# A change to a kernel

A Trainium2 kernel in raw Bass. Each change is traced through the code before it is run; then its result is given, and at the end why.

## The inputs

From the reference program:

~~~python
D_MODEL = 1024
BATCH = 1
SEQ = 256
DEPTH = 2
MIX_WIDTH = D_MODEL
GDN_HEADS = 4
GDN_HEAD_DIM = 128
GDN_WIDTH = GDN_HEADS * GDN_HEAD_DIM
GDN_CONV = 4
GDN_CHUNK = 64
NSA_HEADS = 8
NSA_KV_HEADS = 2
NSA_HEAD_DIM = 64
NSA_WIDTH = NSA_HEADS * NSA_HEAD_DIM
NSA_KV_WIDTH = NSA_KV_HEADS * NSA_HEAD_DIM
CMP_LEN = 32
CMP_STRIDE = 16
CMP_HIDDEN = 2 * NSA_HEAD_DIM
SEL_BLOCK = 64
N_SELECT = 16
WINDOW = 512
Q_BLOCK = 128
ROPE_THETA = 500000.0
ROT_DIM = NSA_HEAD_DIM // 4
D_FF = 2816
N_ADA = 9
NORM_EPS = 1e-6
IN_SIZES = (3 * GDN_WIDTH, GDN_WIDTH, GDN_HEADS, GDN_HEADS,
            NSA_WIDTH, NSA_KV_WIDTH, NSA_KV_WIDTH, NSA_KV_WIDTH,
            NSA_KV_WIDTH, NSA_KV_WIDTH, NSA_KV_WIDTH, 3 * NSA_HEADS)
IN_WIDTH = sum(IN_SIZES)
N_MIXERS = 2
N_META = 16
BLOCK = 128
EPS = 1e-6
NEG_INF = -1e30
FOX_HEADS = 16
FOX_HEAD_DIM = D_MODEL // FOX_HEADS
FOX_IN = 3 * D_MODEL + FOX_HEADS
FOX_FORGET_BIAS = 2.0
HG_HEADS = 8
HG_KEY_DIM = 128
N_GROUPS = 4
TOP_K = 2
def setup_inputs(seed=0):
    out = dict(first_inputs(seed))
    for name, value in second_inputs(seed + 1).items():
        if name != "x":
            out[name + "_2"] = value
    return out
def setup_inputs(seed=0):
    import zlib
    import numpy as np
    out = dict(_drawn_inputs(seed))
    spreads = {}
    factors = {'norm_g': 2.789,
     'gdn_norm_g': 5.031,
     'cmp_pe_k': 4.696,
     'nsa_norm_g': 4.081,
     'fox_norm_2': 3.613,
     'fox_b_f_2': 2.75,
     'fox_q_norm_2': 4.021,
     'fox_k_norm_2': 7.068,
     'hg_norm_2': 3.996,
     'hg_b_f_2': 64.0,
     'hg_lb_logits_2': 2.976,
     'hg_o_norm_2': 14.468,
     'moe_b_grp_2': 23.765,
     'moe_b_rt_2': 16.221,
     'moe_norm_2': 6.003}
    for name, (base, spread) in spreads.items():
        noise = np.random.default_rng([zlib.crc32(name.encode()), seed]).standard_normal(out[name].shape)
        drawn = base * np.exp(spread * noise) if base else spread * noise
        out[name] = jnp.asarray(drawn.astype(out[name].dtype))
    for name, factor in factors.items():
        out[name] = (out[name] * factor).astype(out[name].dtype)
    return out
~~~

## The kernel

This version passes the check below. Parts that the changes do not touch are left out, as marked.

~~~python
from contextlib import ExitStack
import numpy as np
import concourse.bass as bass
from concourse import mybir
P = 128
D = 1024
KC = D // P
T1 = 256
META = 16
T2 = T1 + META
DEPTH = 2
NADA = 9 * D // P
# ... lines 13 to 15 left out
NE = 32
W = 64
SLOTS = 2 * T2
# ... lines 19 to 24 left out
RING = 8
COLS = 256
# ... lines 27 to 38 left out
def layout(items):
    at, out = 0, {}
    for name, width in items:
        out[name] = (at, width)
        at += width
# ... lines 44 to 50 stand in the diff
                    ("moe_g", 2 * KC), ("a_log", DEPTH * GH), ("dt", DEPTH * GH), ("moe_b", DEPTH * 36),
                    ("fox_bf_row", FOXH), ("w2k", DEPTH * 64), ("w2v", DEPTH * 64), ("pek", DEPTH * 16),
                    ("pev", DEPTH * 16), ("wf", KC * FOXH), ("wr", DEPTH * KC * 36)])
def stage_list():
    out = [("ada", 0, 0, ADA_PART)]
    for l in range(DEPTH):
        out += [("ffn", l, 0), ("mix", l), ("ffn", l, 1)]
# ... lines 58 to 85 stand in the diff
            out += [("foxin", s, "pe") for s in range(12)] + [("foxout", s, "pe") for s in range(4)]
        elif st[0] == "hg":
            out += [("hgin", s, "pe") for s in range(16)] + [("hgout", s, "pe") for s in range(4)]
        elif st[0] == "moe":
            steps = [(e, h) for e in range(NE) for h in range(2)]
            out += [("egate", st[1], *steps[0], "pe"), ("eup", st[1], *steps[0], "pe")]
            for s in range(len(steps)):
                if s + 1 < len(steps):
                    out += [("egate", st[1], *steps[s + 1], "pe"), ("eup", st[1], *steps[s + 1], "pe")]
# ... lines 95 to 105 stand in the diff
            out.append(("up_done", count["up_done"] + 2))
            continue
        if s[0] in ("up", "eup"):
            name, n = "up_done", 2
# ... lines 110 to 116 stand in the diff
        out.append((name, count[name]))
# ... lines 118 to 121 left out
def stage_jobs(st):
    out = []
    if st[0] == "mix":
        out += [("qkv", c, c // 2, c % 2 * P, "act") for c in range(12)]
        out += [("z", c, 6 + c // 2, c % 2 * P, "act") for c in range(4)]
        out += [("nq", c, 8 + c // 2, c % 2 * P, "act") for c in range(4)]
        out += [("nk", 0, 10, 0, "act"), ("vc", 0, 10, P, "act")]
        for i, slab in ((1, 11), (2, 12)):
            out += [("nk", i, slab, 0, "act")] + [("vtok", (i - 1, t), slab, P, "dve") for t in range(2)]
        out += [("gba", t, 13, 0, "dve") for t in range(2)]
        out += [("cmp", c, 14 + c, 0, "act") for c in range(2)]
        out += [("out", c, 16 + c // 2, c % 2 * P, "dve") for c in range(KC)]
    elif st[0] == "fox":
        out += [("fq", c, c // 2, c % 2 * P, "dve") for c in range(2 * KC)]
        out += [("fv", (i, t), 8 + i, 0, "act") for i in range(4) for t in range(3)]
        out += [("out", c, 12 + c // 2, c % 2 * P, "dve") for c in range(KC)]
    elif st[0] == "hg":
        out += [("hq", c, c // 2, c % 2 * P, "act") for c in range(2 * KC)]
        out += [("hv", (i, t), 8 + i, 0, "act") for i in range(4) for t in range(3)]
        out += [("hgate", c, 12 + c // 2, c % 2 * P, "act") for c in range(KC)]
        out += [("out", c, 16 + c // 2, c % 2 * P, "dve") for c in range(KC)]
    return out
def job_table(stages):
    jobs, read, n = [], [], {"act": 0, "dve": 0}
    for st in stages:
# ... lines 147 to 151 left out
def x_written(stages):
    out, steps, jobs, dve_jobs, h = [("x_in", 32)], 0, 0, 0, 0
    for st in stages:
        h += KC if st[0] != "ada" else 0
        if st[0] in ("ffn", "moe"):
            steps += FFN_STEPS if st[0] == "ffn" else 2 * NE
            out.append(("y_added", KC * steps))
        elif st[0] in ("mix", "fox", "hg"):
# ... lines 160 to 223 left out
def const_pack():
# ... lines 225 to 235 left out
    lev = [((q // (2 * s) == k // (2 * s)) & (q % (2 * s) >= s) & (k % (2 * s) < s)).astype(float)
           for s in (2 ** i for i in range(LEVELS))]
    out["lev"] = np.concatenate(lev, axis=1)
    out["levT"] = np.concatenate([m.T for m in lev], axis=1)
    out["cneg"] = np.concatenate([np.where(16 * np.arange(NCMP)[None] + 31 <= t0 + q, 0.0, NEG) for t0, _ in KT1], axis=1)
    d = r % 64
# ... lines 242 to 247 stand in the diff
    plan = slab_plan(stages)
    slabs = np.zeros((len(plan), P, SLAB), np.float32)
    for i, s in enumerate(plan):
# ... lines 251 to 258 left out
class Marks:
    def __init__(self, noted=None):
        self.noted = noted
        self.seen = {}
    def put(self, engine, key):
        seen = self.seen.setdefault(engine, {})
        assert key not in seen, key
        seen[key] = len(seen) + 1
    def value(self, engine, key):
        return self.noted[engine][key] if self.noted else 1
def build(nc, ap, stages, marks):
    plan = slab_plan(stages)
    free = releases(plan)
    with ExitStack() as ctx:
        sb = lambda name, shape, dt=F32: ctx.enter_context(nc.sbuf_tensor(name, shape, dt))
# ... lines 274 to 289 left out
        cond = sb("cond", [P, KC])
        rstd = sb("rstd", [P, T2])
        acc = sb("acc", [P, 4, COLS])
        arena, arena_parts = twice("arena", [P, 21640])
        ps = ctx.enter_context(nc.psum_tensor("ps", [P, 8, 512], F32))
        col = lambda name, i=0, n=1: vec[:, VEC[name][0] + i:VEC[name][0] + i + n]
        cst = lambda name, i=0, n=P: const[:, CONST[name][0] + i:CONST[name][0] + i + n]
        ident, ones, upper = cst("ident"), cst("ones"), cst("upper")
        eps = cst("eps", 0, 1)
        def view(at, *shape, whole=arena):
# ... lines 300 to 302 left out
                return v
# ... lines 304 to 311 stand in the diff
            *(f"{n}{l}" for l in range(2) for n in ("gb_in", "gb_ps", "gb_ready", "gated", "xe_ready",
                                                    "sparse_pe", "sparse_act", "sparse_dve")))}
        slot_loaded = [sem(f"slot{i}_loaded") for i in range(RING)]
        def slab_here(eng, i):
            eng.wait_ge(slot_loaded[i % RING], 16 * (i // RING + 1))
        def slab_view(i, k=KC):
            return ring[:, i % RING, :].rearrange("p (k n) -> p k n", k=k)
# ... lines 319 to 322 left out
        block = ctx.enter_context(nc.Block())
        @block.sync
        def _(sp):
            sp.dma_start(vec[:], ap["vec"]).then_inc(s["consts"], 16)
            sp.dma_start(const[:], ap["const"]).then_inc(s["consts"], 16)
            sp.dma_start(x[:, :, META:T2], ap["xT"].rearrange("p (k n) -> p k n", k=KC)).then_inc(s["x_in"], 16)
            sp.dma_start(x[:, :, 0:META], ap["metaT"].rearrange("p (k n) -> p k n", k=KC)).then_inc(s["x_in"], 16)
            sp.dma_start(arena[:, 0:T1].bitcast(I32), ap["pos"]).then_inc(s["pos_in"], 16)
            def load(i):
                if i >= RING:
                    name, value = free[i - RING]
                    sp.wait_ge(s[name], value)
                w = slab_width(plan[i])
                sp.dma_start(ring[:, i % RING, 0:w], ap["slabs"][i, :, 0:w]).then_inc(slot_loaded[i % RING], 16)
            at, t = 0, 0
            for st in stages:
                if st[0] != "moe":
                    n = len(slab_plan([st]))
                    for i in range(at, at + n):
                        load(i)
                    at += n
                    t += FFN_STEPS if st[0] == "ffn" else 0
                    continue
                total, body = 3 * 2 * NE, 24
                trips = (total - 10) // body
                for i in range(at, at + 10):
                    load(i)
                with sp.Fori(0, trips) as it:
                    for k in range(body):
                        slot = (at + 10 + k) % RING
                        step, r = divmod(k, 3)
                        if r < 2:
                            sp.wait_ge(s["up_done"], it * 16 + 2 * (t + step + 2))
                        else:
                            sp.wait_ge(s["y_done"], it * (8 * KC) + KC * (t + step + 1))
                        src = ap["slabs"][bass.ds(it * body + (at + 10 + k), 1)].rearrange("o p c -> (o p) c")
                        sp.dma_start(ring[:, slot, :], src).then_inc(slot_loaded[slot], 16)
                for i in range(at + 10 + body * trips, at + total):
                    load(i)
                at += total
                t += 2 * NE
            name, value = x_written(stages)[-1]
            sp.wait_ge(s[name], value)
            sp.dma_start(ap["outT"].rearrange("p (k n) -> p k n", k=KC), x[:, :, META:T2]).then_inc(s["out_done"], 16)
            sp.wait_ge(s["out_done"], 16)
        def stepper(engine, l=None):
            eng = {"pe": nc.tensor, "act": nc.scalar, "dve": nc.vector}[engine]
# ... lines 370 to 373 left out
            def await_(other, *key):
                eng.wait_ge(s[name(other)], marks.value(name(other), key))
# ... lines 376 to 381 left out
        UU, PPP, LO = 0, 1024, 2048
        KCMP, HC, VCMP, CB = SMALL + 264, 11108, 11168, 11296
        VB, KBE, KD, DECT, LL, QE, TT, OT, NW, STATE, VN = (11300, 12324, 13348, 14372, 15396, 16420, 17444, 18468,
# ... lines 385 to 391 left out
        for st_ in stages:
            job_at.append(job_at[-1] + len(stage_jobs(st_)))
# ... lines 394 to 400 stand in the diff
        before = lambda q, e: sum(j[4] == e for j in jobs[:job_at[q]])
# ... lines 402 to 432 left out
        slab_at = [0]
# ... lines 434 to 444 left out
        def norm_of(st):
# ... lines 446 to 450 left out
            at = KC * st[1] if at is None else at
# ... lines 452 to 506 stand in the diff
            def w(name, value, per_trip):
# ... lines 508 to 512 left out
            def run_jobs(q, st, lo, hi, slab, job, rhs=h):
                n = T1 if st[0] == "mix" else T2
                seen = None
                for i, (kind, idx, sl, c0, _) in list(enumerate(stage_jobs(st)))[lo:hi]:
# ... lines 517 to 526 stand in the diff
                        pe.wait_ge(s[job_read[j - 4][0]], job_read[j - 4][1])
                    wt = slab_view(nth_slab(st, slab, sl))
                    if kind == "cmp":
                        wt, kc2 = slab_view(nth_slab(st, slab, sl), 16), view(KC2, 2, 2, T1)
# ... lines 531 to 537 left out
                    elif kind in ("vtok", "gba", "fv", "hv"):
# ... lines 539 to 541 left out
                        if kind == "gba":
                            wt = ring[:, nth_slab(st, slab, sl) % RING, 0:KC * 32].rearrange("p (k n) -> p k n", k=KC)
# ... lines 544 to 550 left out
                    mm.then_inc(s["proj_done"], 1)
            def gdn(q, l):
# ... lines 553 to 584 left out
                tri, uu, pp, lo = view(TT, 8, P), view(UU, 8, P), view(PPP, 8, P), view(LO, 8, P)
                for lev in range(LEVELS):
                    for t in range(2):
                        await_("dve", q, "lo", lev, t)
# ... lines 589 to 593 left out
                        for i in range(GH):
# ... lines 595 to 600 stand in the diff
                            await_("dve", q, "vb", t)
# ... lines 602 to 610 left out
                        if lev < LEVELS - 1:
                            for i in range(GH):
                                p = GH * t + i
# ... lines 614 to 619 stand in the diff
                        mm = nc.tensor.matmul(ps[:, 6 + t, i * P:(i + 1) * P], qo[:, 4 + i, t * P:(t + 1) * P],
# ... lines 621 to 728 left out
                tiles = KT1 if st[0] == "mix" else KT2
# ... lines 730 to 878 left out
            def sparse_pe(q, l, slab, t0):
                mark2, await2 = stepper("pe", l)
                steps = 2 * NE
                def up_s(k):
# ... lines 883 to 896 left out
                    mm.then_inc(s["up_done"], 2)
                def down_s(k):
# ... lines 899 to 910 left out
                    mm.then_inc(s["y_done"], KC)
# ... lines 912 to 940 left out
                for d in range(KC):
                    if d >= 4:
                        pe.wait_ge(s["y_added"], KC * (t0 + steps) - 2 * KC + 2 * (d - 3))
# ... lines 944 to 959 left out
            def dense_pe(q, l, slab, t0):
# ... lines 961 to 967 left out
                def step(k):
# ... lines 969 to 995 left out
            def norm(n_norm, n):
                for k in range(KC):
                    if k % 4 == 0:
# ... lines 999 to 1017 stand in the diff
                return nc.tensor.matmul(out, w_lo, v_hi, start=False, stop=stop)
            def up_split(t, i, n, first=False):
                for f in range(2):
# ... lines 1021 to 1023 left out
                    for j, b in ((0, 0), (1, 2)):
                        if f == 0:
                            pe.wait_ge(s["w_lo"], split_at[i + j] + 1)
                        hi, lo = hi_slab(i + j), low_view(i + j)
# ... lines 1028 to 1031 left out
                    mm.then_inc(s["up_done"], 1)
            def down_split(t, i, n, first=False):
                hi, lo = hi_slab(i, 2), low_view(i, 2)
                pe.wait_ge(s["hid_done"], 2 * t + 2)
                pe.wait_ge(s["w_lo"], split_at[i] + 1)
                for d in range(KC):
# ... lines 1038 to 1043 left out
                    mm.then_inc(s["y_done"], 1)
            def up(t, i, n, first=False):
                for f in range(2):
# ... lines 1047 to 1049 left out
                    for j, b in ((0, 0), (1, 2)):
                        if f == 0:
                            slab_in(i + j)
                        wt = slab_view(i + j)
# ... lines 1054 to 1056 left out
                    mm.then_inc(s["up_done"], 1)
            def down(t, par, i, n, first=False):
                wt = slab_view(i, 2)
                w("hid_done", 2 * t + 2, 16)
                slab_in(i)
                for d in range(KC):
                    if not (first and d < 2):
                        w("y_added", KC * t + d - 1, 8 * KC)
                    for f in range(2):
                        mm = nc.tensor.matmul(bank(4 + d % 2, n), wt[:, f, d * P:(d + 1) * P], hid[:, par, f, 0:n],
# ... lines 1067 to 1080 stand in the diff
                n_norm += 1
                n_mul += KC
                n_ready += KC if shift else 0
                if st[0] == "final":
                    continue
                pe.wait_ge(s["h_ready" if shift else "h_mul"], n_ready if shift else n_mul)
                if st[0] == "ffn":
                    pe.wait_ge(s["h_lo"], KC * (n_ffn + 1))
                    n_ffn += 1
                    up_split(t, slab, n, first=(t == 0))
                    slab += 2
                    for a in range(FFN_STEPS):
# ... lines 1093 to 1114 stand in the diff
                    await_("dve", q, "y_gdn")
# ... lines 1116 to 1151 left out
        def _(act):
# ... lines 1153 to 1156 left out
            def link(ins):
                chain[0] += 1
                ins.then_inc(s["act_chain"], 1)
                act.wait_ge(s["act_chain"], chain[0])
            def split_hi(i):
                m = split_at[i]
                slab_here(act, i)
                if m >= HI_RING:
                    name, value = free[split_slabs[m - HI_RING]]
# ... lines 1166 to 1173 stand in the diff
                    await_("dve", q, "conv", g)
# ... lines 1175 to 1211 left out
                for lev in range(LEVELS):
                    for t in range(2):
                        await_("pe", q, "p", lev, t)
                        if lev:
# ... lines 1216 to 1221 stand in the diff
                mark(nc.scalar.activation(nw, four(1), ACT.Copy, scale=-1.0), q, "nw")
                await_("pe", q, "vn", 0)
                mark(nc.scalar.copy(vn[:, 0:4], four(2)), q, "vn", 0)
# ... lines 1225 to 1264 left out
                def copy(n):
                    br, i, j = units[n]
                    _, _, vv, tiles, keys = attn_operands(st, br, i, j)
                    qn = tiles[i][1]
                    await_("pe", q, "turn", n)
                    if n >= 2:
                        await_("pe", q, "pv", n - 2)
                    for e in range(2):
                        c = 0
                        if vv[e][0][1] < P:
                            kn = vv[e][0][1]
                            ins = nc.scalar.copy(pt[0:kn, n % 2, e, 0:qn], ps[0:kn, 4 + e, 0:qn])
                            c = 1
                        if c < len(vv[e]):
                            m = len(vv[e])
                            ins = nc.scalar.copy(pt[:, n % 2, e, c * P:m * P], ps[:, 4 + e, c * P:m * P])
                    mark(ins, q, "pt", n)
# ... lines 1282 to 1293 left out
                tiles = KT1 if st[0] == "mix" else KT2
# ... lines 1295 to 1324 left out
            def value_in(q, job, i):
                idx = stage_jobs(("fox",))[i][1]
                act.wait_ge(s["proj_done"], job + i + 1)
                size = KT2[idx[1]][1]
                nc.scalar.copy(view(FV, 3, D)[0:size, idx[1], idx[0] * COLS:(idx[0] + 1) * COLS],
                               ps[0:size, (job + i) % 4, 0:COLS]).then_inc(s["proj_act"], 1)
# ... lines 1331 to 1463 left out
            def dense_act(q, l, t0):
                steps = 2 * NE
                def gates(e):
                    w(f"gb_ps{l}", e + 1, 4)
                    nc.scalar.copy(view(GBC, 2, T2)[:, e % 2], bank(6, T2)).then_inc(s[f"gb_ready{l}"], 1)
# ... lines 1469 to 1496 left out
            def norm(q, n_norm, n_h, n, shift, splits=()):
                name, value = written[q]
                act.wait_ge(s[name], value)
                for i in range(2):
                    nc.scalar.activation(sq[:, 4 * i:4 * i + 4, 0:n], x[:, 4 * i:4 * i + 4, T2 - n:T2], ACT.Square)\
                        .then_inc(s["sq_ready"], 1)
                for i in splits:
                    split_hi(i)
                act.wait_ge(s["ss_ready"], n_norm + 1)
                link(nc.scalar.activation(rstd[:, 0:n], bank(7, n), ACT.Ln, scale=1.0 / D, bias=eps))
                nc.scalar.activation(rstd[:, 0:n], rstd[:, 0:n], ACT.Exp, scale=-0.5).then_inc(s["rstd_ready"], 1)
                if shift:
                    for k in range(KC):
                        act.wait_ge(s["h_mul"], n_h + k + 1)
# ... lines 1511 to 1513 left out
                        nc.scalar.activation(h[:, k, 0:n], h[:, k, 0:n], ACT.Identity, bias=shift(k))\
                            .then_inc(s["h_ready"], 1)
# ... lines 1516 to 1518 left out
            act.wait_ge(s["consts"], 32)
            nc.scalar.activation(cond[:], col("c", 0, KC), ACT.Silu).then_inc(s["cond_ready"], 1)
            act.wait_ge(s["table_ready"], 2)
            nc.scalar.activation(sin[:], sin[:], ACT.Sin).then_inc(s["rope_ready"], 1)
            nc.scalar.activation(cos[:], cos[:], ACT.Sin).then_inc(s["rope_ready"], 1)
            t = n_norm = n_h = 0
# ... lines 1525 to 1530 stand in the diff
                norm(q, n_norm, n_h, n, shift, seq[0:2])
                n_norm += 1
                n_h += KC
                if st[0] == "ffn":
                    for i in seq[2:5]:
                        split_hi(i)
                    for u in range(2 * t, 2 * (t + FFN_STEPS)):
# ... lines 1538 to 1540 left out
                                split_hi(i)
# ... lines 1542 to 1552 stand in the diff
                        src = bank((job + i) % 4, T1)
                        if kind == "z":
                            ins = nc.scalar.activation(zs[:, idx], src, ACT.Silu)
# ... lines 1556 to 1563 left out
                    for c in range(2):
                        act.wait_ge(s["proj_done"], job + 31 + c)
# ... lines 1566 to 1589 left out
        def _(dve):
# ... lines 1591 to 1594 left out
            def link(ins):
                chain[0] += 1
                ins.then_inc(s["dve_chain"], 1)
                dve.wait_ge(s["dve_chain"], chain[0])
            def tick(ins):
                chain[0] += 1
                ins.then_inc(s["dve_chain"], 1)
                return chain[0]
            mark, await_ = stepper("dve")
            def conv(q, l):
# ... lines 1605 to 1607 left out
                for g in range(3):
                    for tap in range(4):
                        for c in range(4 * g, 4 * g + 4):
# ... lines 1611 to 1618 left out
                                                                     op0=ALU.mult, op1=ALU.add)
# ... lines 1620 to 1627 stand in the diff
                    src, xd = bank((job + first + c) % 4, n), x[:, c, T2 - n:T2]
                    if st[0] == "mix":
# ... lines 1630 to 1634 left out
            def gdn(q, l, job):
# ... lines 1636 to 1715 left out
                tri, uu, lo = view(TT, 8, P), view(UU, 8, P), view(LO, 8, P)
# ... lines 1717 to 1719 left out
                for lev in range(LEVELS):
# ... lines 1721 to 1726 left out
                        mark(nc.vector.tensor_tensor(lo[:, s4], dd[:, s4], m4, ALU.mult), q, "lo", lev, t)
# ... lines 1728 to 1738 left out
                    for t in range(2):
# ... lines 1740 to 1748 left out
                        mark(nc.vector.tensor_tensor(uu[:, s4], uu[:, s4], four(2 + t), ALU.subtract), q, "u", lev, t)
# ... lines 1750 to 1755 stand in the diff
# ... lines 1756 to 2046 left out
                def take(e):
                    at = dve.value_load(expert_at(e, trip[0]), min_val=0, max_val=SLOTS)
                    w("y_done", KC * (t0 + 2 * e + 2), 8 * KC)
                    if e:
                        w("y_added", KC * (t0 + 2 * e), 8 * KC)
                    ins = nc.vector.tensor_copy(view(YS, KC, SLOTS + W)[:, :, bass.ds(at, W)],
                                                ps[:, 4 + e % 2, :].rearrange("p (k n) -> p k n", k=KC))
                    if e < NE - 1:
                        ins.then_inc(s["y_added"], 2 * KC)
                    else:
                        mark2(ins, "ys")
# ... lines 2058 to 2092 left out
                    mark(nc.vector.tensor_scalar(r[:, 52:56], cst("iota", 0, 4)[0:size], r[:, 104:105], None,
                                                 ALU.is_equal), q, "goh", t)
# ... lines 2095 to 2137 left out
            def dense_dve(q, l, t0):
# ... lines 2139 to 2156 left out
                def step(k):
# ... lines 2158 to 2184 left out
            def norm(n_norm, n_h, n, scale, shift, out, last):
# ... lines 2186 to 2188 left out
                dve.wait_ge(s["rstd_ready"], n_norm + 1)
                for k in range(KC):
# ... lines 2191 to 2198 stand in the diff
                                        col("ada_b", l * NADA + 2 * lo, 2 * (hi - lo)), ALU.add)\
                    .then_inc(s["ada_col"], 1)
            def split_lo(i):
                dve.wait_ge(s["w_hi"], split_at[i] + 1)
                wt = slab_view(i)
                nc.vector.tensor_tensor(low_view(i), wt, hi_slab(i).bitcast(F32), ALU.subtract)\
                    .then_inc(s["w_lo"], 1)
# ... lines 2206 to 2214 left out
            def fold(l, i, n):
                dve.wait_ge(s["ada_col"], n)
# ... lines 2217 to 2223 left out
                dve.wait_ge(s["dve_chain"], v)
# ... lines 2225 to 2236 left out
            def rope_tables():
# ... lines 2238 to 2240 left out
                hi = float(np.float32(6.28125))
                mid = float(np.float32(two_pi - hi))
                lo = float(np.float32(two_pi - hi - mid))
                magic = 12582912.0
                link(nc.vector.tensor_copy(ang, pos))
                link(nc.vector.tensor_scalar(ang, ang, cst("invf", 0, 1), None, ALU.mult))
                for out, quarter in ((sin, 0.0), (cos, 0.25)):
# ... lines 2248 to 2250 left out
                    link(nc.vector.scalar_tensor_tensor(out=r, in0=whole, scalar=-hi, in1=ang, op0=ALU.mult, op1=ALU.add))
                    link(nc.vector.scalar_tensor_tensor(out=r, in0=whole, scalar=-mid, in1=r, op0=ALU.mult, op1=ALU.add))
# ... lines 2253 to 2272 stand in the diff
                if st[0] in ("ffn", "mix"):
                    fold(st[1], 1 if st[0] == "mix" else 2 * st[2], n_ada)
# ... lines 2275 to 2282 left out
                if st[0] == "ffn":
                    gate = lambda d: gate_col(st[1], 2 * st[2], d)
                    for k in range(KC):
                        dve.wait_ge(s["h_ready"], n_ready - KC + k + 1)
                        dve.wait_ge(s["h_hi"], KC * n_ffn + k + 1)
# ... lines 2288 to 2293 left out
                    for a in range(FFN_STEPS):
                        for i in seq[5 + 3 * a:8 + 3 * a]:
                            split_lo(i)
                        if a + 1 < FFN_STEPS:
# ... lines 2298 to 2310 stand in the diff
                    t += 2 * NE
                elif st[0] in ("mix", "fox", "hg"):
                    job = job_at[q]
                    if st[0] == "mix":
                        conv(q, st[1])
                        for i, (kind, idx, _, _, eng) in enumerate(stage_jobs(st)[:30]):
                            if eng == "dve":
                                dve.wait_ge(s["proj_done"], job + i + 1)
                                if kind == "vtok":
                                    ins = nc.vector.tensor_copy(view(VT, 2, 2, P)[:, idx[0], idx[1]],
                                                                bank((job + i) % 4, P))
# ... lines 2322 to 2330 stand in the diff
                    elif st[0] == "hg":
# ... lines 2332 to 2336 left out
                    first = {"mix": 32, "fox": 28, "hg": 36}[st[0]]
                    y_out(q, st, job, first, n)
def kernel(**inputs):
    import concourse.bacc as bacc
    from concourse.bass_utils import run_bass_kernel_spmd
    stages = stage_list()
    arrays = host_arrays({k: np.asarray(v) for k, v in inputs.items()}, stages)
    noted = None
    for _ in range(2):
# ... lines 2346 to 2354 left out
~~~

## The check

Each version is built for the chip and then run in the instruction-level simulator with its race detector on. The run must end, and the outputs must be finite and agree with the reference within bounds. A version can fail by a data race, a semaphore race, a deadlock, NaN or inf, wrong values, a read of memory that it has not written, or a refusal by the build. The simulator fills memory that was never written with NaN and refuses most reads of bytes that still belong to an earlier tile.

## Change 1, to the kernel above

~~~diff
--- before.py
+++ after.py
@@ -44,7 +44,7 @@
     return out, at
 CONST, NCONST = layout([("ident", P), ("ones", P), ("upper", P), ("negrow", T2), ("strict", P), ("blk64", P),
                         ("rope", P), ("lev", LEVELS * P), ("levT", LEVELS * P), ("cneg", 2 * NCMP),
-                        ("invf", 1), ("eps", 1), ("iota", SLOTS)])
+                        ("invf", 1), ("eps", 1), ("sel", 1), ("iota", SLOTS)])
 VEC, NVEC = layout([("c", KC), ("ada_b", DEPTH * NADA), ("norm_g", DEPTH * 3 * KC), ("final_g", KC),
                     ("conv", DEPTH * 4 * 12), ("gdn_g", DEPTH), ("nsa_g", DEPTH), ("fox_g", KC), ("qg", 1),
                     ("kg", 1), ("hg_g", KC), ("hg_bf", KC), ("hg_lb", 2 * KC), ("hg_og", 1),
@@ -58,28 +58,26 @@
     return out + [("final",), ("fox",), ("moe", 0), ("hg",), ("moe", 1)]
 ADA_PART = KC * 3 * P // COLS
 def ada_share(l, i, step):
-    for at, layer, first in (((0, 0), 0, ADA_PART), ((0, 1), 1, 0), ((1, 0), 1, ADA_PART)):
-        if (l, i) == at:
-            return layer, first + step, first + step + 1 + (step == FFN_STEPS - 1)
-    return 0, 0, 0
+    return (step, step + 1 + (step == FFN_STEPS - 1)) if (l, i) == (0, 0) else (0, 0)
 FFN_STEPS = F // STEP
 def slab_plan(stages):
     out = []
     for st in stages:
         if st[0] == "ada":
-            out += [("ada", st[1], s, "dve") for s in range(st[2], st[3])]
+            out += [("ada", st[1], s, "pe") for s in range(st[2], st[3])]
         elif st[0] == "ffn":
             out += [("gate", st[1], st[2], 0, "pe"), ("up", st[1], st[2], 0, "pe")]
             for s in range(FFN_STEPS):
                 if s + 1 < FFN_STEPS:
                     out += [("gate", st[1], st[2], s + 1, "pe"), ("up", st[1], st[2], s + 1, "pe")]
                 out += [("down", st[1], st[2], s, "pe")]
-                layer, lo, hi = ada_share(st[1], st[2], s)
-                out += [("ada", layer, i, "dve") for i in range(lo, hi)]
+                lo, hi = ada_share(st[1], st[2], s)
+                out += [("ada", st[1], ADA_PART + i, "pe") for i in range(lo, hi)]
         elif st[0] == "mix":
             for s in range(14):
                 out += [("mixin", st[1], s, "pe")]
-                out += [("ada", st[1], 2 * ADA_PART + s, "dve")] if s < ADA_PART else []
+                out += [("ada", st[1], 2 * ADA_PART + s, "pe")] if s < ADA_PART else []
+            out += [("ada", 1, s, "pe") for s in range(2 * ADA_PART)] if st[1] == 0 else []
             out += [("cmpw", st[1], s, "pe") for s in range(2)]
             out += [("mixout", st[1], s, "pe") for s in range(4)]
         elif st[0] == "fox":
@@ -95,11 +93,13 @@
                 out += [("edown", st[1], *steps[s], "pe")]
     return out
 def nth_slab(st, slab, n):
-    return slab + n + (min(n, ADA_PART) if st[0] == "mix" else 0)
+    if st[0] != "mix":
+        return slab + n
+    return slab + n + min(n, ADA_PART) + (2 * ADA_PART if n >= 14 and st[1] == 0 else 0)
 def slab_width(s):
     return KC * 32 if s[0] == "mixin" and s[2] == 13 else SLAB
 def releases(plan):
-    count = dict(up_done=0, y_done=0, ada_acc=0, proj_done=0)
+    count = dict(up_done=0, y_done=0, ada_rows=0, proj_done=0)
     out = []
     for s in plan:
         if s[0] in ("gate", "egate"):
@@ -110,7 +110,7 @@
         elif s[0] in ("down", "edown"):
             name, n = "y_done", KC
         elif s[0] == "ada":
-            name, n = "ada_acc", 1
+            name, n = "ada_rows", 1
         else:
             name, n = "proj_done", slab_jobs(s)
         count[name] += n
@@ -242,6 +242,7 @@
     inv = np.power(np.float32(500000.0), -(d % 8).astype(np.float32) * np.float32(2.0 / ROT))
     out["invf"] = np.where(d < ROT, inv, 0.0)[:, None]
     out["eps"] = np.full((P, 1), 1e-6)
+    out["sel"] = (r % 32 == 0)[:, None]
     out["iota"] = np.broadcast_to(np.arange(SLOTS)[None], (P, SLOTS))
     return np.ascontiguousarray(np.concatenate([np.asarray(out[n], np.float32) for n in CONST], axis=1))
 def host_arrays(a, stages):
@@ -304,8 +305,8 @@
             names = "abcd"[:len(shape)]
             return v.rearrange(f"p ({' '.join(names)}) -> p {' '.join(names)}", **dict(zip(names, shape)))
         s = {n: sem(n) for n in (
-            "consts", "x_in", "pos_in", "cond_ready", "table_ready", "act_chain", "dve_chain", "pool_chain",
-            "sq_ready", "ss_ready", "rstd_ready", "h_mul", "h_ready", "ada_acc", "ada_chain", "ada_col", "w_hi", "w_lo",
+            "consts", "x_in", "pos_in", "cond_ready", "table_ready", "act_chain", "dve_chain",
+            "sq_ready", "ss_ready", "rstd_ready", "h_mul", "h_ready", "ada_rows", "ada_acc", "ada_col", "w_hi", "w_lo",
             "h_hi", "h_lo",
             "up_done", "silu_done", "hid_done", "y_done", "y_added", "proj_done", "proj_act",
             "proj_dve", "ada_ps", "rope_ready", "out_done", "pe_step", "act_step", "dve_step",
@@ -394,7 +395,9 @@
         proj_end = lambda q: job_at[q] + 30
         def shares_of(st):
             if st[0] == "ffn":
-                return (FFN_STEPS, ADA_PART) if ada_share(*st[1:], 0)[2] else (0, 0)
+                return (1, ADA_PART) if ada_share(*st[1:], 0)[1] else (0, 0)
+            if st[0] == "mix" and st[1] == 0:
+                return 2, 3 * ADA_PART
             return (1, ADA_PART) if st[0] in ("ada", "mix") else (0, 0)
         shares_before = lambda q: sum(shares_of(r)[0] for r in stages[:q])
         ada_before = lambda q: sum(shares_of(r)[1] for r in stages[:q])
@@ -452,55 +455,6 @@
             return (T1 if st[0] == "final" else T2), (lambda k: col(name, at + k)), None
         def gate_col(l, i, k):
             return mod[:, l, (3 * i + 2) * KC + k:(3 * i + 2) * KC + k + 1]
-        def by_pool(st, n):
-            return st[0] == "ffn" or (st[0] == "ada" and n % 3 == 1)
-        def sum_slab(eng, steps, i, n):
-            slab_here(eng, i)
-            if n >= 4:
-                eng.wait_ge(s["ada_ps"], n - 3)
-            wt = slab_view(i)
-            for k in range(KC):
-                if k == 0:
-                    ins = nc.vector.tensor_scalar(acc[:, n % 4, :], wt[:, 0, :], cond[:, 0:1], None, ALU.mult)
-                else:
-                    if k == KC - 1 and n:
-                        eng.wait_ge(s["ada_acc"], n)
-                    ins = nc.vector.scalar_tensor_tensor(out=acc[:, n % 4, :], in0=wt[:, k, :], scalar=cond[:, k:k + 1],
-                                                         in1=acc[:, n % 4, :], op0=ALU.mult, op1=ALU.add)
-                if k < KC - 1:
-                    steps[0] += 1
-                    ins.then_inc(s["ada_chain"], 1)
-                    eng.wait_ge(s["ada_chain"], steps[0])
-            ins.then_inc(s["ada_acc"], 1)
-        @block.gpsimd
-        def _(pool):
-            pool.wait_ge(s["cond_ready"], 1)
-            n = done = 0
-            for q, st in enumerate(stages):
-                for i in range(slab_at[q], slab_at[q + 1]):
-                    if plan[i][0] != "ada":
-                        continue
-                    if by_pool(st, n):
-                        slab_here(pool, i)
-                        wt = slab_view(i)
-                        c = cond.rearrange("p (k n) -> p k n", n=1).to_broadcast([P, KC, COLS])
-                        ins = nc.gpsimd.tensor_tensor(wt, wt, c, ALU.mult)
-                        half = KC // 2
-                        while half:
-                            ins.then_inc(s["pool_chain"], 1)
-                            done += 1
-                            pool.wait_ge(s["pool_chain"], done)
-                            if half > 1:
-                                out = wt[:, 0:half]
-                            else:
-                                pool.wait_ge(s["ada_acc"], n)
-                                if n >= 4:
-                                    pool.wait_ge(s["ada_ps"], n - 3)
-                                out = acc[:, n % 4:n % 4 + 1]
-                            ins = nc.gpsimd.tensor_tensor(out, wt[:, 0:half], wt[:, half:2 * half], ALU.add)
-                            half //= 2
-                        ins.then_inc(s["ada_acc"], 1)
-                    n += 1
         @block.tensor
         def _(pe):
             trip = [None]
@@ -517,10 +471,10 @@
                     j = job + i
                     b = j % 4
                     if sl != seen:
-                        if st[0] == "mix" and 3 <= sl < 14:
-                            if sl == 3:
-                                pe.wait_ge(s["ada_col"], shares_before(q))
-                            ada_cols(ada_before(q) + sl - 3, sl - 3)
+                        if st[0] == "mix" and 1 <= sl < 13:
+                            ada_slot(slab + 2 * sl - 1, ada_before(q) + sl - 1, sl - 1, shares_before(q))
+                        elif st[0] == "mix" and sl == 13:
+                            ada_cols(ada_before(q) + ADA_PART - 1, ADA_PART - 1)
                         slab_here(pe, nth_slab(st, slab, sl))
                         seen = sl
                     if j >= 4:
@@ -595,6 +549,7 @@
                             p = GH * t + i
                             mm = nc.tensor.matmul(ps[:, t, i * P:(i + 1) * P], lo[:, p], uu[:, p], start=True, stop=True)
                         mark(mm, q, "p", lev, t)
+                    ada_level(q, l, 4 * lev, 4 * lev + 1)
                     for t in range(2):
                         await_("act", q, "p", lev, t)
                         if lev == 0:
@@ -614,6 +569,9 @@
                                 mm = nc.tensor.matmul(ps[:, 4 + t, i * P:(i + 1) * P], pp[:, p], tri[:, p],
                                                       start=True, stop=True)
                             mark(mm, q, "tp", lev, t)
+                    ada_level(q, l, 4 * lev + 1, 4 * lev + 4)
+                if l == 0:
+                    pe.wait_ge(s["ada_col"], shares_before(q) + 2)
                 for t in range(2):
                     await_("dve", q, "l", t)
                     for i in range(GH):
@@ -999,19 +957,34 @@
                         pe.wait_ge(s["sq_ready"], 2 * n_norm + k // 4 + 1)
                     mm = nc.tensor.matmul(bank(7, n), ones, sq[:, k, 0:n], start=(k == 0), stop=(k == KC - 1))
                 mm.then_inc(s["ss_ready"], 1)
+            def ada_rows(i, n, b):
+                slab_here(pe, i)
+                if n:
+                    pe.wait_ge(s["ada_acc"], n)
+                wt = slab_view(i)
+                for k in range(KC):
+                    strip = slice(32 * (k % 4), 32 * (k % 4) + 32)
+                    mm = nc.tensor.matmul(ps[strip, b, 0:COLS], cond[:, k:k + 1].to_broadcast([P, 32]), wt[:, k],
+                                          start=(k < 4), stop=(k >= 4))
+                mm.then_inc(s["ada_rows"], 1)
             def ada_cols(n, j):
                 pe.wait_ge(s["ada_acc"], n + 1)
                 for f in range(2):
                     mm = nc.tensor.matmul(ps[:, 6, 300 + 2 * j + f:301 + 2 * j + f], acc[:, n % 4, f * P:(f + 1) * P],
-                                          ones[:, 0:1], start=True, stop=True)
+                                          cst("sel", 0, 1), start=True, stop=True)
                 mm.then_inc(s["ada_ps"], 1)
-            def share_cols(st, step, n, m):
-                _, lo, hi = ada_share(st[1], st[2], step)
-                if hi > lo:
-                    pe.wait_ge(s["ada_col"], m)
-                    for j in range(hi - lo):
-                        ada_cols(n + j, j)
-                return n + hi - lo, m + (hi > lo)
+            def ada_slot(i, n, j, taken, b=7):
+                if j:
+                    ada_cols(n - 1, j - 1)
+                elif taken:
+                    pe.wait_ge(s["ada_col"], taken)
+                ada_rows(i, n, b)
+            def ada_level(q, l, lo, hi):
+                if l == 0:
+                    for j in range(lo, min(hi, 2 * ADA_PART)):
+                        ada_slot(slab_at[q] + 26 + j, ada_before(q) + ADA_PART + j, j, shares_before(q) + 1)
+                    if lo <= 2 * ADA_PART < hi:
+                        ada_cols(ada_before(q) + 3 * ADA_PART - 1, 2 * ADA_PART - 1)
             def thirds(out, w_hi, w_lo, v_hi, v_lo, start, stop):
                 nc.tensor.matmul(out, w_hi, v_hi, start=start, stop=False)
                 nc.tensor.matmul(out, w_hi, v_lo, start=False, stop=False)
@@ -1067,14 +1040,14 @@
                                               start=(f == 0), stop=(f == 1))
                     mm.then_inc(s["y_done"], 1)
             pe.wait_ge(s["consts"], 32)
-            slab = t = n_norm = n_ada = n_share = n_mul = n_ready = n_ffn = 0
+            slab = t = n_norm = n_mul = n_ready = n_ffn = 0
             for q, st in enumerate(stages):
                 slab = slab_at[q]
                 if st[0] == "ada":
-                    for a in range(st[2], st[3]):
-                        ada_cols(n_ada, a - st[2])
-                        n_ada += 1
-                    n_share += 1
+                    pe.wait_ge(s["cond_ready"], 1)
+                    for a in range(ADA_PART):
+                        ada_slot(slab + a, a, a, 0, 4 + a % 2)
+                    ada_cols(ADA_PART - 1, ADA_PART - 1)
                     continue
                 n, _, shift = norm_of(st)
                 norm(n_norm, n)
@@ -1093,22 +1066,23 @@
                         if a + 1 < FFN_STEPS:
                             up_split(t + 1, slab, n)
                             slab += 2
-                        if a:
-                            n_ada, n_share = share_cols(st, a - 1, n_ada, n_share)
+                        if a and hi:
+                            ada_slot(share, ada_before(q) + a - 1, a - 1, shares_before(q))
                         down_split(t, slab, n, first=(t == 0))
                         t += 1
-                        _, lo, hi = ada_share(st[1], st[2], a)
+                        lo, hi = ada_share(st[1], st[2], a)
+                        share = slab + 1
                         slab += 1 + hi - lo
-                    n_ada, n_share = share_cols(st, FFN_STEPS - 1, n_ada, n_share)
+                    if hi:
+                        for j in range(lo, hi):
+                            ada_slot(share + j - lo, ada_before(q) + j, j, shares_before(q))
+                        ada_cols(ada_before(q) + ADA_PART - 1, ADA_PART - 1)
                 elif st[0] == "mix":
                     job = job_at[q]
                     run_jobs(q, st, 0, 30, slab, job)
                     pe.wait_ge(s["proj_act"], act_before(q) + 24)
                     pe.wait_ge(s["proj_dve"], dve_before(q) + 6)
-                    ada_cols(n_ada + ADA_PART - 1, ADA_PART - 1)
-                    n_ada += ADA_PART
-                    n_share += 1
-                    pe.wait_ge(s["ada_col"], n_share)
+                    pe.wait_ge(s["ada_col"], shares_before(q) + 1)
                     nsa_rope(q, st[1])
                     await_("dve", q, "roped", 3)
                     gdn(q, st[1])
@@ -1166,8 +1140,11 @@
                     act.wait_ge(s[name], value)
                 nc.scalar.copy(hi_slab(i), slab_view(i)).then_inc(s["w_hi"], 1)
             mark, await_ = stepper("act")
-            def take(j):
-                act.wait_ge(s["proj_done"], j + 1)
+            def take_rows(n, b=7):
+                act.wait_ge(s["ada_rows"], n + 1)
+                if n >= 4:
+                    act.wait_ge(s["ada_ps"], n - 3)
+                nc.scalar.copy(acc[:, n % 4, :], ps[:, b, 0:COLS]).then_inc(s["ada_acc"], 1)
             def gdn(q, l):
                 qi, qo = view(QI, 12, T1 + 3), view(QO, 12, T1)
                 for g in range(3):
@@ -1216,6 +1193,9 @@
                             await_("pe", q, "tp", lev - 1, t)
                         mark(nc.scalar.copy(pp[:, 4 * t:4 * t + 4], ps[:, t, :].rearrange("p (a n) -> p a n", a=4)),
                              q, "p", lev, t)
+                    if l == 0:
+                        for j in range(4 * lev, min(4 * lev + 4, 2 * ADA_PART)):
+                            take_rows(ada_before(q) + ADA_PART + j)
                 four = lambda b: ps[:, b, :].rearrange("p (a n) -> p a n", a=4)
                 nw, vn, st1, ot = view(NW, 4, P), hid_v, view(STATE, 4, P), view(OT, 4, T1)
                 await_("pe", q, "w")
@@ -1525,6 +1505,8 @@
             for q, st in enumerate(stages):
                 slab = slab_at[q]
                 if st[0] == "ada":
+                    for a in range(ADA_PART):
+                        take_rows(a, 4 + a % 2)
                     continue
                 n, scale, shift = norm_of(st)
                 seq = split_seq(q, st)
@@ -1542,11 +1524,22 @@
                         if u >= 2:
                             act.wait_ge(s["hid_done"], u - 1)
                         silu(u, u % 2, n)
+                        a = u // 2 - t
+                        if u % 2 and a >= 2 and ada_share(st[1], st[2], a)[1]:
+                            take_rows(ada_before(q) + a - 2)
+                    if ada_share(st[1], st[2], 0)[1]:
+                        for j in range(FFN_STEPS - 2, ADA_PART):
+                            take_rows(ada_before(q) + j)
                     t += FFN_STEPS
                 elif st[0] == "mix":
                     job = job_at[q]
                     qi, zs, nqk = view(QI, 12, T1 + 3), view(ZS, 4, T1), view(NQK, 7, T1)
-                    for i, (kind, idx, _, _, eng) in enumerate(stage_jobs(st)[:30]):
+                    seen = 0
+                    for i, (kind, idx, sl, _, eng) in enumerate(stage_jobs(st)[:30]):
+                        if sl != seen:
+                            seen = sl
+                            if sl < 13:
+                                take_rows(ada_before(q) + sl - 1)
                         if eng != "act":
                             continue
                         act.wait_ge(s["proj_done"], job + i + 1)
@@ -1620,8 +1613,6 @@
                             if tap < 3:
                                 mark(ins, q, "tap", tap, c)
                     mark(ins, q, "conv", g)
-                    for j in range(4 * g, 4 * g + 4):
-                        ada_sum(slab_at[q] + 2 * j + 1, ada_before(q) + j)
             def y_out(q, st, job, first, n):
                 for c in range(KC):
                     dve.wait_ge(s["proj_done"], job + first + c + 1)
@@ -1750,6 +1741,8 @@
                         if lev < LEVELS - 1:
                             mark(nc.vector.tensor_tensor(tri[:, s4], tri[:, s4], four(4 + t), ALU.subtract),
                                  q, "t", lev, t)
+                if l == 0:
+                    ada_col(1, 0, 2 * ADA_PART, ada_before(q) + 3 * ADA_PART)
                 att = view(ATT, 8, P)
                 for t in range(2):
                     s4 = slice(4 * t, 4 * t + 4)
@@ -2191,8 +2184,6 @@
                     ins = nc.vector.scalar_tensor_tensor(out=out[:, k], in0=x[:, k, T2 - n:T2], scalar=scale(k),
                                                          in1=rstd[:, 0:n], op0=ALU.mult, op1=ALU.mult)
                     ins.then_inc(s["h_mul"], 1)
-            def ada_sum(i, n):
-                sum_slab(dve, ada_steps, i, n)
             def ada_col(l, lo, hi, slabs):
                 dve.wait_ge(s["ada_ps"], slabs)
                 nc.vector.tensor_tensor(mod[:, l, 2 * lo:2 * hi], ps[:, 6, 300:300 + 2 * (hi - lo)],
@@ -2253,20 +2244,15 @@
                     link(nc.vector.scalar_tensor_tensor(out=r, in0=whole, scalar=-lo, in1=r, op0=ALU.mult, op1=ALU.add))
                     link(nc.vector.tensor_scalar(r, r, quarter * two_pi, 3.1415925, ALU.add, ALU.min))
                     nc.vector.tensor_scalar(out[:], r, -3.1415925, None, ALU.max).then_inc(s["table_ready"], 1)
-            ada_steps = [0]
             dve.wait_ge(s["consts"], 32)
             dve.wait_ge(s["pos_in"], 16)
             rope_tables()
             dve.wait_ge(s["cond_ready"], 1)
             dve.wait_ge(s["x_in"], 32)
-            t = n_norm = n_ada = n_h = n_ready = ada_slabs = n_ffn = 0
+            t = n_norm = n_ada = n_h = n_ready = n_ffn = 0
             for q, st in enumerate(stages):
                 if st[0] == "ada":
-                    for a in range(st[2], st[3]):
-                        if not by_pool(st, ada_slabs):
-                            ada_sum(slab_at[q] + a - st[2], ada_slabs)
-                        ada_slabs += 1
-                    ada_col(st[1], st[2], st[3], ada_slabs)
+                    ada_col(st[1], st[2], st[3], ADA_PART)
                     n_ada += 1
                     continue
                 n, scale, shift = norm_of(st)
@@ -2298,13 +2284,8 @@
                             hidden_split(t + 1, n)
                         y_add(t, n, gate, first=(t == 0))
                         t += 1
-                        layer, lo, hi = ada_share(st[1], st[2], a)
-                        if a and hi > lo:
-                            ada_col(layer, lo - 1, lo, ada_slabs)
-                            n_ada += 1
-                        ada_slabs += hi - lo
-                    if hi > lo:
-                        ada_col(layer, lo, hi, ada_slabs)
+                    if ada_share(st[1], st[2], 0)[1]:
+                        ada_col(st[1], ADA_PART, 2 * ADA_PART, ada_before(q) + ADA_PART)
                         n_ada += 1
                 elif st[0] == "moe":
                     moe_dve(q, st[1], t)
@@ -2322,9 +2303,8 @@
                                 else:
                                     ins = nc.vector.tensor_copy(view(SMALL, 2, 32)[:, idx], bank((job + i) % 4, 32))
                                 ins.then_inc(s["proj_dve"], 1)
-                        ada_slabs += ADA_PART
-                        ada_col(st[1], 2 * ADA_PART, 3 * ADA_PART, ada_slabs)
-                        n_ada += 1
+                        ada_col(st[1], 2 * ADA_PART, 3 * ADA_PART, ada_before(q) + ADA_PART)
+                        n_ada += shares_of(st)[0]
                         nsa_rope(q, st[1])
                         gdn(q, st[1], job)
                         attention(q, st)
~~~

### Trace

**Step 1. The hunks in order.**
- CONST gains `("sel", 1)`; `const` and the "const" input grow by one fp32 column.
- `ada_share`, `slab_plan`: only ffn (0,0) keeps a share. Mix 0 gains 24 slabs of layer 1 after its 14 `mixin`.
- `nth_slab`, `releases`: new offset; ada slabs are released by `ada_rows`.
- `const_pack`: `sel` is `r % 32 == 0`.
- Semaphores: `pool_chain` and `ada_chain` go, `ada_rows` comes.
- `shares_of`: new counts. `by_pool`, `sum_slab` and the gpsimd block go.
- PE: `run_jobs`, gdn levels, `ada_rows`, `ada_slot`, `ada_level`, the ada, ffn and mix stages; banks 4, 5, 7 and bank 6 from column 300.
- ACT: `take_rows` copies PSUM to `acc` in the ada, ffn, mix and gdn code.
- DVE: loses its sums; `ada_col` calls move, one of them after the levels.

**Step 2. Are the sums the same?** `ADA_PART` is 8*3*128/256 = 12. In `ada_rows`, k=0..3 write strips 0, 32, 64 and 96 with `start=(k < 4)`; k=4..7 add to the same strips. The Trainium skill (PSUM) says `first_mm` clears bits per bank and written quadrant, so four starts in one bank do not clear each other. Each strip holds 32 equal rows, the sum for k and k+4. `cst("sel", 0, 1)` picks rows 0, 32, 64 and 96, so `ada_cols` adds each strip once. All 128 partitions of `acc` are written before it is read. The value is right.

**Step 3. Are the operands legal?** The stationary operand is `cond[:, k:k+1].to_broadcast([P, 32])`, the moving one `wt[:, k]` of 256 columns, and the output fits in 1 KiB of a bank. The Trainium skill (TensorE) allows a column tile at 0/32/64/96 given by the output's start partition. ACT reads PSUM and writes SBUF, which is allowed. `sel` goes from bool to float32 in the pack. It comes in by the const DMA and PE waits `consts` 32. Legal by what is printed.

**Step 4. The ada stage.** PE waits `cond_ready` 1. a=0: rows 0 into bank 4. a=1: `ada_cols(0,0)` waits `ada_acc` 1, then rows 1 into bank 5. a=11: cols 10 waits 11, rows 11 into bank 5; then cols 11 waits 12. ACT's `take_rows(4, 4)` waits `ada_rows` 5 and `ada_ps` 1, so acc slot 0 has been read by cols 0. Cols n-1 always precede rows n on PE, so the ACT wait can be met. DVE waits `ada_ps` 12. Each of the three semaphores has one incrementing engine, whose order fixes the counts.

**Step 5. ffn (0,0), indices.** Plan offsets: g0 0, u0 1, g1 2, u1 3, d0 4, ada0 5, g2 6, u2 7, d1 8, ada1 9. After a=0, `share = slab + 1` is 5. At a=1 PE runs up 2, then `ada_slot(5, 12, 0, 1)`. At a=10 it uses j=9; the tail runs j=10 and 11 and cols 23. ACT takes j=0..8 at a=2..10, then `range(9, 12)`. Both sides count 12, and DVE waits `ada_ps` 24.

**Step 6. Can ffn deadlock?** At loop a PE stops in cols a-2 until ACT has passed `silu` of step a. That silu waits `hid_done` u-1, at most 2(t+a), which is hidden a-1; it needs DVE's earlier `y_add(a-3)`, whose down is done. It also needs up a, issued in loop a-1. ACT's splits there lie in omitted lines; DVE splits `seq[5 + 3 * a:8 + 3 * a]`, up to d(a+1) at offset 8+4a, which needs offset 4a, d(a-1), released. If ACT follows the same grouping there is no cycle; its placement is not printed.

**Step 7. Bank 7 in ffn.** The norm's sum in bank 7 is read by `Ln` before `h` exists, and up waits for `h`, so rows 12 comes later. The next norm's write comes after cols 23, which waited `ada_acc` 24. Bank 6 is rewritten only after `pe.wait_ge(s["ada_col"], taken)`. Ordered both ways.

**Step 8. Mix projections.** sl=1 uses slab+1 (ada0), sl=12 slab+23 (ada11); `mixin` 13 is at 25. For mix 0, ada slabs of layer 1 are at 26..49 and `nth_slab` of 14 is 14+12+24 = 50. PE emits rows sl-1 before the jobs of sl; ACT takes them before those jobs, even for slabs whose later jobs are DVE's. Jobs use banks 0..3 by `b = j % 4`. At sl=13 cols 11 is emitted, DVE's `ada_col` waits 36, and PE waits `shares_before(q) + 1` = 3 before `nsa_rope`.

**Step 9. gdn levels, layer 0.** Level 0: PE marks "p", rows 36 (j=0) into bank 7, waits ACT's "p", later does cols 36 and rows 37, and so to rows 39. ACT makes both "p" copies, then takes j=0..3. Level 1's first slot needs acc 39, taken at the end of ACT's level 0. ACT's level-1 copies need "tp" of level 0, marked before the second `ada_level`. Level 5 ends with j=23. Level 6 calls `ada_level(q, l, 24, 25)`: an empty range and then cols 59. Does level 6 exist? `LEVELS` is in an omitted line; masks that must cover 128 rows with s up to 64 need seven, so 24 is reached.

**Step 10. After the levels.** DVE's `ada_col(1, 0, 24, 60)` waits cols 59, which PE emits in level 6 without needing DVE's later work. It reads columns 300..347 of bank 6. The next printed writer, `ps[:, 6 + t, i * P:(i + 1) * P]`, comes after PE waits `ada_col` 4. Bank 7 has been copied by then because cols 59 waited `ada_acc` 60.

**Step 11. Do banks 6 and 7 hold live data during the levels?** Printed level matmuls use t and 4+t; DVE reads 2+t and 4+t. "vb" is awaited after the first `ada_level`, so that wait would not order a DVE read of bank 7 for it before rows 36. Which bank it uses is in omitted lines; nothing printed puts one in 6 or 7.

**Step 12. Share counts and moved data.** Shares: ada 1, ffn 2, mix 0 adds 2 for 4, mix 1 makes 5. `ada_before` of mix 1 is 12+12+36 = 60. DVE's `n_ada` follows: `fold` for ffn (1,0) waits 4, after layer 1's columns 0..47 are written. Mix 1 adds columns 48..71 before ffn (1,1). Nothing is read early.

**Step 13. Removed waits and names.** The Pool block took its in-place ring writes and their waits with it. Ada slabs now have one reader, PE, and `ada_rows` fires on its last matmul; TensorE matmuls complete in order by the Trainium skill. The removed ACT helper `take(j)` has no printed caller. `const` grows by 4 bytes.

**Step 14. Weighing.** No printed line gives a fault. The riskiest new access is the bank 6 and 7 use inside the levels, closed at its far end by `pe.wait_ge(s["ada_col"], shares_before(q) + 2)`; at its near end it rests on omitted lines, where a bank race would be the likeliest failure. The forecast is a pass.

Verdict before the run: it passes the check (chance of passing: 77 in 100).

### Result

The version passed the check. It also gave the right result on a Trainium2 chip.

## Why change 1 passed

A near version failed with a data race:

~~~text
RaceCondition: Single-core race (core 0)
READ(cond) without proper synchronization with prior op WRITE(cond) which is Activation instruction #1, but this READ is only synchronized with Activation instructions through #0.
Prior Instruction I-19634 : ACT Activation wait:S[consts]>=32 out=[dt.float32@cond_set:[[8, 128], [1, 8]]] in=[dt.float32@vectors_set:[[1495, 128], [1, 8]], 0, 1, 0] func=ActivationFunctionType.Silu  update:S[cond_ready]++1
[cut]
~~~

From that version to this one:

~~~diff
--- before.py
+++ after.py
@@ -1045,4 +1045,5 @@
                 slab = slab_at[q]
                 if st[0] == "ada":
+                    pe.wait_ge(s["cond_ready"], 1)
                     for a in range(ADA_PART):
                         ada_slot(slab + a, a, a, 0, 4 + a % 2)
~~~

The change moves the conditioning products to TensorE. PE becomes a new reader of `cond`, as the stationary operand in `cond[:, k:k + 1].to_broadcast([P, 32])`. ScalarE writes those bytes with the `Silu` that increments `cond_ready`.

In the old kernel PE read only `acc` and `ones` for this work. The readers of `cond` were Pool and DVE, guarded by `pool.wait_ge(s["cond_ready"], 1)` and `dve.wait_ge(s["cond_ready"], 1)`. The Pool wait went with its block, and the DVE wait holds back only DVE.

PE's other early waits do not order it after that write. `consts` at 32 only lets the `Silu` itself start, and `slab_here` covers the slab. The first `ada_rows` has n = 0, so it skips the `ada_acc` wait.

The near version lacked exactly `pe.wait_ge(s["cond_ready"], 1)`. Its message names the write, I-19634, and says the read is synchronized with Activation only through #0, while the write is #1. The cut message does not print the reader; likely it is the first matmul of `ada_rows`. The added line makes PE wait for the increment attached to that `Silu`, and covers all later reads in PE's stream.

The rule is the Trainium skill's architecture page: engines run in parallel and are ordered only through semaphores. The message confirms it.

The trace in hindsight. Step 4 decided it, with "PE waits `cond_ready` 1", though it did not say that PE is a new reader; step 14 ranked banks 6 and 7 as riskier. Step 6 is false at two edges: "up to d(a+1) at offset 8+4a" fails at a=9, since no gate and up slabs follow there; d10 sits at 42, not 44. Its "offset 4a, d(a-1)" fails at a=0, where offset 0 is g0. The step's conclusion is unaffected.

Steps 6, 9 and 11 rested on omitted lines: ACT's split placement, `LEVELS`, and bank use in the levels. The pass settles for the simulator that no deadlock follows from the splits, that level 6 is reached (else `ada_ps` would stop short of 60), and that no race was reported on banks 6 and 7. The separately reported chip run gave the right result.

To carry over. When work moves to another engine, list each operand that engine now reads for the first time and find a wait in its own stream for the writer. A wait in the removed block does not cover it, and a wait on another engine does not by itself.
